# A change to a kernel

A Trainium2 kernel in Tile. Each change is traced through the code before it is run; then its result is given, and at the end why.

## The inputs

From the reference program:

~~~python
D_MODEL = 1024
BATCH = 1
SEQ = 512
DEPTH = 1
GRID_W = 64
CTX_LEN = 256
CHUNK = 64
HG_HEADS = 8
HG_DK = 128
HG_DV = 128
HG_WIDTH = HG_HEADS * HG_DK
MA_INNER = 2 * D_MODEL
MA_HEAD_DIM = 64
MA_HEADS = MA_INNER // MA_HEAD_DIM
MA_GROUPS = 8
MA_STATE = 128
MA_CONV = 5
MA_XB = MA_INNER + MA_GROUPS * MA_STATE
MA_XBC = MA_XB + MA_GROUPS * MA_STATE
PEER_HEADS = 8
PEER_NKEYS = 128
PEER_EXPERTS = PEER_NKEYS * PEER_NKEYS
PEER_TOPK = 16
PEER_DKEY = 256
PEER_BLOCK = 128
DN_ALPHA = (2.0 * DEPTH) ** 0.25
DN_BETA = (8.0 * DEPTH) ** -0.25
LN_EPS = 1e-6
STATE_SIZES = (HG_WIDTH, HG_WIDTH, HG_WIDTH, MA_XB, MA_HEADS, MA_HEADS)
READ_SIZES = (HG_WIDTH, HG_WIDTH, MA_GROUPS * MA_STATE, MA_INNER, D_MODEL, D_MODEL)
STATE_DIM = sum(STATE_SIZES)
IN_DIM = STATE_DIM + sum(READ_SIZES)
kernel_name = 'hybrid_hgrn2_ssd_peer_dit_block'
_first_inputs = setup_inputs
_narrow_inputs = setup_inputs
~~~

The reference program's inputs, by name, type and shape:

~~~text
x: float32 [1, 512, 1024]
c: float32 [1, 1024]
ctx: float32 [1, 256, 1024]
c_ctx: float32 [1024]
w_ada: float32 [1, 1024, 6144]
b_ada: float32 [1, 6144]
w_in: float32 [1, 1024, 13376]
hg_lb_logits: float32 [2, 2, 1024]
hg_norm_w: float32 [1, 128]
ma_conv_w: float32 [1, 4096, 5]
ma_conv_b: float32 [1, 4096]
ma_dt_bias: float32 [1, 2, 32]
ma_a_log: float32 [1, 2, 32]
ma_d: float32 [1, 32]
ma_norm_w: float32 [1, 2048]
w_branch_a: float32 [1, 1024, 1024]
w_branch_b: float32 [1, 2048, 1024]
w_out: float32 [1, 1024, 1024]
ln1_g: float32 [1, 1024]
ln1_b: float32 [1, 1024]
peer_wq: float32 [1, 1024, 2048]
peer_subkeys: float32 [1, 8, 2, 128, 128]
peer_u: float32 [1, 16384, 1024]
peer_v: float32 [1, 16384, 1024]
ln2_g: float32 [1, 1024]
ln2_b: float32 [1, 1024]
~~~

## The kernel

This version passes the check below. Parts that the changes do not touch are left out, as marked.

~~~python
import itertools
import math
from contextlib import ExitStack
import numpy as np
import concourse.bass as bass
import concourse.tile as tile
from concourse import mybir
F32 = mybir.dt.float32
F32R = mybir.dt.float32r
BF = mybir.dt.bfloat16
U8 = mybir.dt.uint8
I32 = mybir.dt.int32
# ... lines 13 to 18 left out
P = 128
D = 1024
KD = 8
T = 512
TT = 4
TC = 256
TA = T + TC
HEADS = 8
GROUPS = 8
EPS = 1e-6
ALPHA = 2.0 ** 0.25
EARLY = 9
NB = 1
HPLAN = ("b", "s", "s", "ss", "s", "ss", "s", "ss")
# ... lines 33 to 39 stand in the diff
    cols = []
    for h in range(HEADS):
        cols += [O_FF + h * P, O_FB + h * P, O_IV + h * P, O_Q + h * P, O_OG + h * P]
    for g in range(GROUPS):
# ... lines 44 to 47 left out
def constants():
    i = np.arange(P)
    a = i[:, None]
    b = i[None, :]
    f = np.float32
    cst = [np.eye(P), a <= b, a >= b, a > b, a < b, np.ones((P, P)), np.broadcast_to(i.astype(f)[None, :], (P, P))]
    return np.ascontiguousarray(np.concatenate([np.asarray(x).astype(f) for x in cst], 1))
C_ID, C_LE, C_GE, C_GT, C_LT, C_ONE, C_IOTA = range(7)
class K:
# ... lines 57 to 59 left out
    def pool(self, name, bufs=1, space=None):
# ... lines 61 to 65 left out
    def setup(self):
        nc, a = self.nc, self.a
        self.cp = self.pool("consts")
        self.st = nc.gpsimd
        self.wp = self.pool("weights")
        self.dram = self.pool("dram", space=DRAM)
        self.pp_cm = self.tc.tile_pool(name="psum", bufs=1, space=PSUM)
        self.pp = self.pp_cm.__enter__()
        cst = self.cp.tile([P, 7, P], F32, name="cst")
# ... lines 75 to 78 left out
        self.ones_r = self.cp.tile([P, P], F32R, name="ones_r")
        nc.vector.tensor_copy(self.ones_r, self.ones)
        self.eps = self.cp.tile([P, 1], F32, name="eps")
# ... lines 82 to 84 left out
    def split(self, hi, lo, src):
        nc = self.nc
        return (nc.scalar.activation(hi, src, AF.Copy),
                nc.vector.tensor_tensor(lo, src, hi.bitcast(F32), op=ALU.subtract))
    def weights(self, src):
        return self.weights_split(*self.weights_load(src))
    def weights_load(self, src):
        w = self.wp.tile([P, KD, P], F32, name="w_raw", bufs=3)
        return w, self.nc.sync.dma_start(w, src)
    def weights_split(self, w, ld):
        wh = self.wp.tile([P, KD, P], F32R, name="w_hi", bufs=2)
        wl = self.wp.tile([P, KD, P], F32R, name="w_lo", bufs=2)
        self.w_ins = (ld,) + self.split(wh, wl, w)
        return wh, wl
    def mm3(self, ps, wts, xh, xl, sl, first=True, last=True, ks=range(KD)):
        nc = self.nc
        wh, wl = wts
        for k in ks:
            h, l = (xh[k][:, sl], xl[k][:, sl]) if isinstance(xh, list) else (xh[:, k, sl], xl[:, k, sl])
            nc.tensor.matmul(ps, lhsT=wh[:, k], rhs=h, start=first and k == ks[0], stop=False)
            nc.tensor.matmul(ps, lhsT=wh[:, k], rhs=l, start=False, stop=False)
            nc.tensor.matmul(ps, lhsT=wl[:, k], rhs=h, start=False, stop=last and k == ks[-1])
    def ada_setup(self):
        nc, a, cp = self.nc, self.a, self.cp
        cc = cp.tile([P, 2, KD], F32, name="cc")
        nc.sync.dma_start(cc, a["cc"])
        nc.scalar.activation(cc, cc, AF.Silu)
        self.cl = cp.tile([P, KD, 32], F32, name="cl")
        for i in range(2):
            nc.vector.tensor_copy(self.cl[:, :, 16 * i:16 * i + 16], cc[:, i].unsqueeze(2).to_broadcast([P, KD, 16]))
        self.bada = cp.tile([P, 48], F32, name="bada")
# ... lines 116 to 120 left out
    def ada_cols(self, blk, row):
        nc = self.nc
        tp = self.ps().rearrange("p (a b c d) -> p a b c d", a=4, b=4, c=2)
        for q in range(4):
            nc.tensor.transpose(tp[:, q].rearrange("p a b c -> p (a b c)"), row[:, q * P:(q + 1) * P], self.ident)
        md = self.cp.tile([P, 2, 4, 4], F32, name=f"mod{blk}")
# ... lines 127 to 130 left out
    def ada_rest(self):
        nc, a = self.nc, self.a
        for blk in (1, 2):
# ... lines 134 to 136 left out
                    w = self.wp.tile([P, D], F32, name="w_raw", bufs=3)
# ... lines 138 to 140 left out
            row = self.cp.tile([P, 512], F32, name=f"ada_row{blk}")
# ... lines 142 to 159 left out
    def ps(self, tag="wk", bufs=6):
        return self.pp.tile([P, 512], F32, name=tag, bufs=bufs)
# ... lines 162 to 167 left out
        for sl in (slice(0, T), slice(T, TA))[:2 if with_ctx else 1]:
            pt = self.ps("mm", 2)[:, :sl.stop - sl.start]
            self.mm3(pt, wts, self.uh, self.ul, sl)
            yield pt
    def tmp(self):
        return self.tpool.tile([P, T], F32, name="tmp", bufs=7)
    def silu_ps(self, dst, ps, n=T):
# ... lines 175 to 177 left out
        nc.scalar.activation(h, ps, AF.Copy, scale=0.5)
        nc.scalar.activation(t, ps, AF.Tanh, scale=0.5)
# ... lines 180 to 192 left out
        nc.scalar.activation(r, ps, AF.Ln, bias=self.eps, scale=1.0 / n)
        nc.scalar.activation(r, r, AF.Exp, scale=-0.5)
        return r
    def hgrn(self):
        nc, a = self.nc, self.a
        with self.tc.tile_pool(name="o", bufs=1, side="right", reuse_waits="tile") as op:
# ... lines 199 to 210 left out
                pa = self.ps("mm", 2)
# ... lines 212 to 215 left out
    def hgrn_heads(self):
        nc, a = self.nc, self.a
        with self.tc.tile_pool(name="hg", bufs=1, reuse_waits="tile") as hp:
# ... lines 219 to 231 left out
            nc.scalar.activation(e, e, AF.Exp)
# ... lines 233 to 239 left out
            cur, before = {}, iter(())
            for _ in self.hgrn_inputs(hp, 0, fm, fa, cur):
                pass
            for h in range(HEADS):
                nxt = {}
                scan = self.hgrn_scan(hp, h, mask, hw, cur)
                if h + 1 < HEADS:
                    plan = zip(HPLAN, self.hgrn_inputs(hp, h + 1, fm, fa, nxt))
                else:
                    self.dt_proj()
                    plan = zip(HLAST, self.gate_b)
# ... lines 251 to 256 stand in the diff
    def hgrn_inputs(self, hp, h, fm, fa, res):
        nc = self.nc
        V, A = nc.vector, nc.scalar
        mul = ALU.mult
        F = hp.tile([P, 2, TA], F32, name="hg_F", bufs=2)
        Kk = hp.tile([P, 2, TA], F32, name="hg_K", bufs=2)
        for d in range(2):
            for n, p in enumerate(self.proj(5 * h + d, True)):
                A.activation(F[:, d, :TC] if n else F[:, d, TC:], p, AF.Tanh, scale=0.5)
                if n == 0:
                    yield
            V.tensor_scalar(F[:, d], F[:, d], fm[:, d, h:h + 1], fa[:, d, h:h + 1], op0=mul, op1=ALU.add)
            V.tensor_scalar(Kk[:, d], F[:, d], -1.0, 1.0, op0=mul, op1=ALU.add)
            yield
        vT = hp.tile([P, TA], F32, name="hg_vT")
        for n, p in enumerate(self.proj(5 * h + 2, True)):
            A.activation(vT[:, :TC] if n else vT[:, TC:], p, AF.Copy)
            if n == 0:
                yield
        v = hp.tile([P, 6, P], F32, name="hg_v", bufs=2)
        for i0, n in ((0, 2), (2, 4)):
# ... lines 278 to 280 left out
            A.activation(v[:, i0:i0 + n], tp[:, :n], AF.Copy)
        yield
# ... lines 283 to 289 left out
    def hgrn_scan(self, hp, h, mask, hw, inputs):
        nc = self.nc
        V, A = nc.vector, nc.scalar
        mul = ALU.mult
# ... lines 294 to 301 left out
        ps = self.ps().rearrange("p (a b) -> p a b", b=P)
# ... lines 303 to 308 left out
        cur, off = F, 0
        for lv in range(9):
# ... lines 311 to 356 left out
            cur, off = nxt, off + nb // 2
# ... lines 358 to 366 left out
        sp = self.ps().rearrange("p (a b) -> p a b", b=P)
# ... lines 368 to 379 left out
        yield
        pr = next(sums)
        r = self.rstd_ps(pr, P)
        o = self.tmp()
        V.tensor_tensor(o, po, r, op=mul)
        V.scalar_tensor_tensor(o, o, hw, sog, op0=mul, op1=mul)
        self.split(self.oh[h], self.ol[h], o)
    def dt_proj(self):
# ... lines 388 to 390 left out
        w = self.wp.tile([P, KD, 64], F32, name="w_raw", bufs=3)
        nc.sync.dma_start(w, a["w_dt"])
        wh = self.wp.tile([P, KD, 64], F32R, name="w_hi", bufs=2)
        wl = self.wp.tile([P, KD, 64], F32R, name="w_lo", bufs=2)
        self.split(wh, wl, w)
        pt, pc = self.ps("mm", 2)[:64], self.ps("mm", 2)[:64, :TC]
        self.mm3(pt, (wh, wl), self.uh, self.ul, slice(0, T))
        self.mm3(pc, (wh, wl), self.uh, self.ul, slice(T, TA))
# ... lines 399 to 402 left out
    def dt_stage(self):
        nc, a = self.nc, self.a
        V, A = nc.vector, nc.scalar
        mul, add = ALU.mult, ALU.add
        sc = self.tpool.tile
        self.wgt = sc([P, 6, 64], F32, name="wgt")
        self.est = sc([P, 5, 2, 32], F32, name="est")
        self.b_scr = self.dram.tile([2, 64, T], F32R, name="b_scr")
        self.l_hl = [sc([64, T], F32R, name=f"l_hl{i}") for i in range(2)]
        with self.tc.tile_pool(name="dt", bufs=1, reuse_waits="tile") as dp:
            col, x = self.dt_col, self.dt_x
            ea = dp.tile([64, 1], F32, name="dt_a")
            A.activation(ea, col[:, 1:2], AF.Exp)
            def t_(nm, dt=F32):
                return dp.tile([64, TA], dt, name="dt_" + nm)
            e, s, y, dt, dA = t_("e"), t_("s"), t_("y"), t_("dt"), t_("dA")
            A.activation(e, x, AF.Abs)
            A.activation(e, e, AF.Exp, scale=-1.0)
# ... lines 421 to 436 left out
            V.copy_predicated(lnd, small, x)
            dtt = dp.tile([P, 6, 64], F32, name="dt_tok")
            dAt = [dp.tile([P, 6, 64], F32, name=f"dA_tok{d}") for d in range(2)]
            for src in (dt, dA):
# ... lines 441 to 443 left out
                if src is dt:
                    A.activation(dtt, tp, AF.Copy)
                else:
                    for d in range(2):
                        V.memset(dAt[d], 0.0)
                        A.activation(dAt[d].rearrange("p c (g d h) -> p (c g) d h", d=2, h=4)[:, :, d],
                                     tp.rearrange("p c (g d h) -> p (c g) d h", d=2, h=4)[:, :, d], AF.Copy)
# ... lines 451 to 455 left out
            A.activation(l.rearrange("p (c t) -> p c t", t=P), lp, AF.Copy)
            self.split(self.l_hl[0], self.l_hl[1], l)
            bias = s[:, :T]
            V.tensor_tensor(bias, lnd[:, TC:], l, op=ALU.subtract)
            b_hl = [dp.tile([64, T], F32R, name=f"b_hl{i}") for i in range(2)]
            self.split(b_hl[0], b_hl[1], bias)
            for i in range(2):
                self.dma_r(self.b_scr[i], b_hl[i])
            wp_ = self.ps()[:, :384].rearrange("p (c n) -> p c n", n=64)
            for c in range(6):
                for d in range(2):
                    nc.tensor.matmul(wp_[:, c], lhsT=self.cst[:, (C_GT, C_LT)[d]], rhs=dAt[d][:, c], start=d == 0, stop=d == 1)
            A.activation(self.wgt, wp_, AF.Exp)
            V.tensor_tensor(self.wgt, self.wgt, dtt, op=mul)
            tp = self.ps()[:, :384]
            for d in range(2):
                nc.tensor.matmul(tp, lhsT=self.ones, rhs=dAt[d].rearrange("p c n -> p (c n)"), start=d == 0, stop=d == 1)
            tp = tp.rearrange("p (c g d h) -> p c g d h", c=6, g=8, d=2)
            A.activation(self.est[:, :, 0].rearrange("p c (g h) -> p c g h", h=4), tp[:, :5, :, 0], AF.Exp)
            for st, c in enumerate((1, 0, 5, 4, 3)):
                A.activation(self.est[:, st, 1].rearrange("p (g h) -> p g h", h=4), tp[:, c, :, 1], AF.Exp)
            self.dump("dt", dt)
            self.dump("wgt", self.wgt)
    def ssd(self):
        nc, a = self.nc, self.a
        V = nc.vector
        with self.tc.tile_pool(name="ssd", bufs=1, reuse_waits="tile") as sp:
            cw = sp.tile([P, 32, 6], F32, name="cw")
            nc.sync.dma_start(cw, a["conv"])
            V.tensor_scalar(cw, cw, 0.5, None, op0=ALU.mult)
            nw = sp.tile([P, 2, 16], F32, name="ma_nw")
            nc.sync.dma_start(nw, a["ma_cols"])
            LH = [sp.tile([24, 8, P], F32R, name=f"LH{i}") for i in range(2)]
            RH = [sp.tile([24, T], F32R, name=f"RH{i}") for i in range(2)]
            ES = sp.tile([24, 4, P], F32R, name="ES")
            for q in range(4):
                st = self.tmp()[:24]
                nc.sync.dma_start(st, a["ssd_sel"][:, q * T:(q + 1) * T])
                if q < 2:
                    dst = [LH[i][:, 4 * q:4 * q + 4].rearrange("p a b -> p (a b)") for i in range(2)]
                else:
# ... lines 497 to 506 stand in the diff
                V.memset(pads[i], 0.0)
                V.memset(padc[i], 0.0)
            self.yz = self.dram.tile([16, P, T], F32, name="yz_scr")
            cnt = [0]
            def conv(idx, ch, dst, with_ctx):
# ... lines 512 to 514 left out
                for n, p in enumerate(self.proj(idx, with_ctx)):
                    tok = n == 0
                    if tok:
                        nc.scalar.activation(pd[:, :, 2:10].rearrange("p w r -> p r w"),
                                             p.rearrange("p (r w) -> p r w", r=8), AF.Copy)
                    else:
                        nc.scalar.activation(pcx[:, 2:2 + TC], p, AF.Copy)
# ... lines 522 to 525 left out
                    ac = part(self.tmp())
# ... lines 527 to 529 left out
                    th = part(self.tmp())
                    nc.scalar.activation(th, ac, AF.Tanh)
                    V.scalar_tensor_tensor(part(dst[:, -T:] if tok else dst), th, 1.0, ac, op0=ALU.add, op1=ALU.mult)
                    yield
            gates = itertools.chain(self.gates_a(), self.gate_b)
            cur, before = {}, iter(())
            for _ in self.ssd_inputs(sp, 0, conv, cur):
# ... lines 537 to 543 stand in the diff
                    plan = zip(LAST, gates)
# ... lines 545 to 550 stand in the diff
        self.yz_cm = self.tc.tile_pool(name="yz", bufs=1, side="right", reuse_waits="tile")
        yzp = self.yz_cm.__enter__()
        self.yzt = [[yzp.tile([P, KD, T], F32R, name=f"yz{i}{j}") for j in range(2)] for i in range(2)]
        def load_yz(k):
            w = self.wp.tile([P, 2, T], F32, name="w_raw", bufs=3)
            nc.sync.dma_start(w, self.yz[k:k + 2].rearrange("k p t -> p k t"))
            self.split(*(y[k // 8][:, k % 8:k % 8 + 2] for y in self.yzt), w)
        k = 0
        for _ in gates:
# ... lines 560 to 565 left out
    def gates_a(self):
        nc = self.nc
        for j in range(8):
            y = self.tmp()
            nc.sync.dma_start(y, self.ya[j])
            t = self.tmp()
            nc.scalar.activation(t, next(self.proj(88 + 2 * j, False)), AF.Tanh, scale=0.5)
            nc.vector.scalar_tensor_tensor(t, t, 1.0, y, op0=ALU.add, op1=ALU.mult)
            self.st.dma_start(self.gab[0, j], t)
            yield
    def gates_b(self):
        for j in range(8):
            t = self.tmp()
            self.nc.scalar.activation(t, next(self.proj(89 + 2 * j, False)), AF.Tanh, scale=0.5)
            self.st.dma_start(self.gab[1, j], t)
            yield
    def ssd_inputs(self, sp, g, conv, res):
        nc = self.nc
        V, A = nc.vector, nc.scalar
        mul, add = ALU.mult, ALU.add
        base = 40 + 6 * g
        xs = []
        for j in range(2):
            xs.append(sp.tile([P, TA], F32, name="xs", bufs=4))
            yield from conv(base + j, 2 * g + j, xs[j], True)
        B = sp.tile([P, TA], F32, name="Bc", bufs=2)
        yield from conv(base + 2, 16 + g, B, True)
        C = sp.tile([P, T], F32, name="Cc", bufs=2)
        z = []
        res.update(xs=xs, B=B, C=C, z=z)
        yield from conv(base + 3, 24 + g, C, False)
        for j in range(2):
            pz = next(self.proj(base + 4 + j, False))
            zz = sp.tile([P, T], F32, name="z", bufs=4)
            h, t = self.tmp(), self.tmp()
            pv = pz.rearrange("p (r w) -> p r w", r=8)
            A.activation(h.rearrange("p (w r) -> p r w", r=8), pv, AF.Copy, scale=0.5)
            A.activation(t.rearrange("p (w r) -> p r w", r=8), pv, AF.Tanh, scale=0.5)
# ... lines 604 to 610 stand in the diff
        xs, B, C, z = (inputs[k] for k in ("xs", "B", "C", "z"))
        for i in range(2):
            self.dma_r(RH[8 * i:8 * i + 8], self.l_hl[i][8 * g:8 * g + 8])
            self.dma_r(LH[16 + 4 * i:20 + 4 * i], self.b_scr[i, 8 * g:8 * g + 8].rearrange("p (c s) -> c p s", s=P))
        xt = sp.tile([P, 6, 256], F32, name="x_tok")
        for j in range(2):
            for i0, n in ((0, 2), (2, 4)):
# ... lines 618 to 620 left out
                A.activation(xt[:, i0:i0 + n, j * P:(j + 1) * P], tp[:, :n], AF.Copy)
        bt = sp.tile([P, 6, P], F32, name="B_tok")
        for i0, n in ((0, 2), (2, 4)):
# ... lines 624 to 626 left out
            A.activation(bt[:, i0:i0 + n], tp[:, :n], AF.Copy)
        yield
        xw = [sp.tile([P, 6, 256], F32, name=f"xw{d}") for d in range(2)]
        for d, c0, c1 in ((0, 0, 2), (1, 0, 2), (0, 2, 5), (1, 3, 6)):
            w = self.wgt[:, c0:c1, 8 * g + 4 * d:8 * g + 4 * d + 4].unsqueeze(3).to_broadcast([P, c1 - c0, 4, 64])
            V.tensor_tensor(xw[d][:, c0:c1].rearrange("p c (h n) -> p c h n", n=64),
                            xt[:, c0:c1].rearrange("p c (h n) -> p c h n", n=64), w, op=mul)
        hs = sp.tile([P, 5, 2, 256], F32, name="h_st")
        for st in range(5):
            ps = self.ps().rearrange("p (a b) -> p a b", b=256)
            for d, c in ((0, st), (1, (1, 0, 5, 4, 3)[st])):
                nc.tensor.matmul(ps[:, d], lhsT=bt[:, c], rhs=xw[d][:, c], start=True, stop=True)
            if st == 0:
                A.activation(hs[:, 0], ps, AF.Copy)
            else:
                w = self.est[:, st, :, 4 * g:4 * g + 4].unsqueeze(3).to_broadcast([P, 2, 4, 64])
                V.tensor_tensor(hs[:, st].rearrange("p d (h n) -> p d h n", n=64),
                                hs[:, st - 1].rearrange("p d (h n) -> p d h n", n=64), w, op=mul)
                V.tensor_tensor(hs[:, st], hs[:, st], ps, op=add)
        yield
        cbp = self.ps().rearrange("p (a b) -> p a b", b=P)
# ... lines 648 to 671 stand in the diff
        for j in range(2):
            if j:
                Ms = scores(j)
            yield
            yi = self.ps()
            for c in range(4):
                for hh in range(2):
# ... lines 679 to 684 stand in the diff
                nc.tensor.matmul(pe, lhsT=ES[:, 2 * d + j], rhs=RH, start=True, stop=True)
                E = self.tmp()
                A.activation(E, pe, AF.Exp)
                pi = self.ps()
                for c in range(4):
                    nc.tensor.matmul(pi[:, c * P:(c + 1) * P],
                                     lhsT=hs[:, 1 + (3 - c if d else c), d, j * P:(j + 1) * P],
                                     rhs=C[:, c * P:(c + 1) * P], start=True, stop=True)
                V.tensor_tensor(E, E, pi, op=mul)
                td.append(E)
            V.tensor_tensor(td[0], td[0], td[1], op=add)
            V.tensor_tensor(td[0], td[0], yi, op=add)
            y = self.tmp()
            V.scalar_tensor_tensor(y, xs[j][:, TC:], nw[:, 1, 2 * g + j:2 * g + j + 1], td[0], op0=mul, op1=add)
            if g == 0 and j == 0:
                self.dump("y0", y)
            V.tensor_tensor(z[j], y, z[j], op=mul)
            ys.append(z[j])
            yield
        sq = [self.tmp() for _ in ys]
# ... lines 705 to 708 left out
        yield
        r = self.rstd_ps(next(sums), 256)
        for j in range(2):
            i = 2 * g + j
            V.scalar_tensor_tensor(ys[j], ys[j], nw[:, 0, i:i + 1], r, op0=mul, op1=mul)
            self.st.dma_start(self.yz[i], ys[j])
            if "yz" in self.dbg:
                nc.sync.dma_start(self.dbg["yz"][i], ys[j])
    def merge(self):
        nc, a, tc = self.nc, self.a, self.tc
        V, A = nc.vector, nc.scalar
        mul, add, sub = ALU.mult, ALU.add, ALU.subtract
        self.tp_cm.__exit__(None, None, None)
        with ExitStack() as rs:
            gm = rs.enter_context(tc.tile_pool(name="gm", bufs=1, reuse_waits="tile"))
            g_t = gm.tile([P, D], F32, name="g_row")
            self.gate_row(2, g_t)
            self.g2 = self.dram.tile([P, D], F32, name="g2_scr")
# ... lines 727 to 735 left out
                    w = self.wp.tile([P, 4, 256], F32, name="w_raw", bufs=3)
# ... lines 737 to 740 left out
                pb = self.ps("mm", 2)
# ... lines 742 to 758 left out
            po = rs.enter_context(tc.tile_pool(name="post", bufs=1, side="right", reuse_waits="tile"))
            wo.append([po.tile([P, KD, 256], F32R, name=f"wo{i}") for i in range(2)])
            load_wo(3)
            row = {}
            for nm in ("ln1_g", "ln1_b"):
                row[nm] = po.tile([P, D], F32, name=nm)
                nc.sync.dma_start(row[nm], a[nm].to_broadcast([P, D]))
            self.x1 = self.dram.tile([TT, P, D], F32, name="x1_scr")
            xs, zs = [], []
            for i in range(TT):
                xs.append(po.tile([P, D], F32, name="x_in", bufs=4))
                nc.sync.dma_start(xs[i], a["x"][i * P:(i + 1) * P])
                A.activation(xs[i], xs[i], AF.Copy, scale=ALPHA)
            def out_proj(i, qs):
                for q in qs:
                    ps = self.ps("mm", 2)[:, :256]
# ... lines 775 to 778 left out
                    sl = slice(q * 256, (q + 1) * 256)
                    t = po.tile([P, 256], F32, name="g_mix", bufs=2)
                    V.tensor_tensor(t, ps, self.g1[:, sl], op=mul)
                    nc.gpsimd.tensor_tensor(xs[i][:, sl], xs[i][:, sl], t, op=add)
            self.acts = self.dram.tile([P, P, T], F32, name="act_scr")
            def tail(*tiles):
                z = [xs[i] for i in tiles]
                self.norm(po, [(x, x) for x in z], row["ln1_g"], row["ln1_b"])
                xn = [po.tile([P, D], F32, name="xn", bufs=2) for _ in z]
                self.norm(po, list(zip(z, xn)))
                for n, i in enumerate(tiles):
                    self.st.dma_start(self.x1[i], z[n])
                    if "x1" in self.dbg:
                        nc.sync.dma_start(self.dbg["x1"][i], z[n])
                    self.modulated_T(po, xn[n], self.uh, self.ul, self.sc2, self.sh2, slice(i * P, (i + 1) * P))
# ... lines 794 to 797 left out
            for i in (2, 3):
                out_proj(i, (0,))
            out_proj(2, (1, 2, 3))
            tail(0)
            out_proj(3, (1, 2, 3))
            tail(1)
            for e in range(EARLY):
                self.u_tile(e, slice(0, 256), gt()[:, :256])
            with tc.issue_after(self.n_ins[1].ins):
                tail(2, 3)
            self.dump("u2h", self.uh.bitcast(F32))
            self.dump("u2l", self.ul.bitcast(F32))
    def u_tile(self, e, sl, act):
        wts = self.weights(self.a["u"][e])
        ps = self.ps("mm", 2)[:, sl]
        self.mm3(ps, wts, self.uh, self.ul, sl)
        self.nc.scalar.activation(act, ps, AF.Gelu)
        self.st.dma_start(self.acts[e, :, sl], act)
    def route(self, pp, iT):
        nc, a = self.nc, self.a
        V, A = nc.vector, nc.scalar
        mul, add = ALU.mult, ALU.add
        sk = pp.tile([P, 16, P], F32, name="subk")
        nc.sync.dma_start(sk, a["subk"])
        s = [pp.tile([P, 16, P], F32, name=f"s{i}") for i in range(TT)]
        for n in range(16):
            wts = self.weights(a["wq"][n])
            pq = self.ps("mm", 2)
            self.mm3(pq, wts, self.uh, self.ul, slice(0, T))
            q = pp.tile([P, T], F32, name="q", bufs=2)
            A.activation(q, pq, AF.Copy)
            pc = self.ps().rearrange("p (a b) -> p a b", b=P)
            for i in range(TT):
                nc.tensor.matmul(pc[:, i], lhsT=q[:, i * P:(i + 1) * P], rhs=sk[:, n], start=True, stop=True)
            for i in range(TT):
                A.activation(s[i][:, n], pc[:, i], AF.Copy)
# ... lines 834 to 840 stand in the diff
            V.match_replace(src, val[:, :8], src, -3.0e38)
            V.max(val[:, 8:], src)
            V.max_index(idx[:, 8:], val[:, 8:], src)
        yield
        for i in range(TT):
            v = pp.tile([P, 8, 2, 16], F32, name="tk_v", bufs=2)
            ix = pp.tile([P, 8, 2, 16], U32, name="tk_i", bufs=2)
            for n in range(16):
                top16(s[i][:, n], v[:, n // 2, n % 2], ix[:, n // 2, n % 2])
                if n % 3 == 2:
                    yield
            xf = pp.tile([P, 8, 2, 16], F32, name="tk_f", bufs=2)
            V.tensor_copy(xf, ix)
            cand = big()
            V.tensor_tensor(cand.rearrange("p h (a b) -> p h a b", b=16), v[:, :, 0].unsqueeze(3).to_broadcast([P, 8, 16, 16]),
                            v[:, :, 1].unsqueeze(2).to_broadcast([P, 8, 16, 16]), op=add)
            tv = pp.tile([P, 8, 16], F32, name="tk_tv", bufs=2)
            pos = pp.tile([P, 8, 16], U32, name="tk_pos", bufs=2)
            for h in range(8):
                top16(cand[:, h], tv[:, h], pos[:, h])
                if h % 2 == 1:
                    yield
            top, tv = tv, pp.tile([P, 8, 16], F32, name="tk_e", bufs=2)
            V.tensor_tensor(tv, top, top[:, :, 0:1].to_broadcast([P, 8, 16]), op=ALU.subtract)
            A.activation(tv, tv, AF.Exp)
            sm = pp.tile([P, 8], F32, name="tk_sm", bufs=2)
# ... lines 867 to 870 left out
            for j in range(2):
# ... lines 872 to 884 left out
                sel = pp.tile([P, 8, 16], F32, name="tk_sel", bufs=4)
# ... lines 886 to 905 left out
    def gates(self, gp, iT):
        nc = self.nc
        V, A = nc.vector, nc.scalar
# ... lines 909 to 911 left out
        for i in range(TT):
            stage = gp.tile([P, P, P], F32, name="stage")
            for t0 in range(0, P, 8):
# ... lines 915 to 917 left out
                def hot(nm):
                    return gp.tile([P, 4, P, 2], BF, name=nm, bufs=2)
# ... lines 920 to 925 left out
                for b in range(2):
# ... lines 927 to 932 left out
                    A.activation(stage[:, :, t1:t1 + 4].rearrange("p i t -> p t i"), ps, AF.Copy)
                yield
            for q in range(4):
                self.st.dma_start(self.G[i, :, 32 * q:32 * q + 32], stage[:, 32 * q:32 * q + 32])
    def peer(self):
        nc, a, tc = self.nc, self.a, self.tc
        V, A = nc.vector, nc.scalar
        self.G = self.dram.tile([TT, P, P, P], F32, name="G_scr")
        acts = self.acts
        vo = self.pool("v_ops")
        with tc.tile_pool(name="peer", bufs=1, reuse_waits="tile") as cp:
            iT = [cp.tile([P, T], BF, name=f"iT{j}") for j in range(5)]
# ... lines 945 to 951 stand in the diff
                    yield
            us = u_stage()
            with tc.tile_pool(name="route", bufs=1, reuse_waits="tile") as pp:
                rt = self.route(pp, iT)
                next(rt)
                for _ in rt:
                    next(us)
            with tc.tile_pool(name="gates", bufs=1, reuse_waits="tile") as gp:
                for n, _ in enumerate(self.gates(gp, iT)):
                    if n % 2:
                        next(us)
                for _ in us:
                    pass
        self.pp_cm.__exit__(None, None, None)
        mul, add, sub = ALU.mult, ALU.add, ALU.subtract
# ... lines 967 to 989 stand in the diff
                    n = e - P + NT
                    if n < 6:
                        vh, vl = (x.rearrange("p a b -> p (a b)")[:, n * D:(n + 1) * D].rearrange("p (a b) -> p a b", b=P)
                                  for x in (self.uh, self.ul))
                    else:
                        vh, vl = (vp.tile([P, KD, P], F32R, name=f"v_late{i}{n}") for i in range(2))
                    self.split(vh, vl, w)
                else:
                    vh, vl = self.weights(a["v"][e])
                return wh, wl, vh.rearrange("p a b -> p (a b)"), vl.rearrange("p a b -> p (a b)")
            def accum(e, i, wh, wl, vh, vl, js=(0, 1)):
                ts = slice(i * P, (i + 1) * P)
                for n, (w, v) in enumerate(((wh, vh), (wh, vl), (wl, vh))):
# ... lines 1003 to 1005 left out
            for e in range(P - NT):
                with ExitStack() as late:
                    if e < 2:
                        for ins in self.u_ins:
                            late.enter_context(tc.issue_after(ins.ins))
# ... lines 1011 to 1020 stand in the diff
                z = zs[i]
                for j in range(2):
                    for e in range(P - NT, P):
                        accum(e, i, *ops[e - P + NT], (j,))
                    sl = slice(j * 512, (j + 1) * 512)
                    t = vp.tile([P, T], F32, name="g_ffn", bufs=2)
                    V.tensor_tensor(t, acc[i][j], g2[:, sl], op=mul)
                    V.tensor_tensor(z[:, sl], z[:, sl], t, op=add)
                self.norm(vp, [(z, z)], row["ln2_g"], row["ln2_b"], 512)
                for j in range(2):
                    sl = slice(j * 512, (j + 1) * 512)
                    nc.sync.dma_start(self.out[i * P:(i + 1) * P, sl], z[:, sl])
    def norm(self, pool, xs, gain=None, shift=None, chunk=D):
        V = self.nc.vector
        mul, add = ALU.mult, ALU.add
        def col(nm, n=1):
            return [pool.tile([P, n], F32, name=nm, bufs=4) for _ in xs]
        st, mv, r, v, t, nb = col("ln_st", 12), col("ln_mv", 2), col("ln_r"), col("ln_v"), col("ln_t"), col("ln_nb")
        N = range(len(xs))
        parts = [slice(c, c + chunk) for c in range(0, D, chunk)]
# ... lines 1041 to 1087 left out
    def front(self):
        nc, a = self.nc, self.a
        V, A = nc.vector, nc.scalar
# ... lines 1091 to 1094 left out
        self.tp_cm = self.tc.tile_pool(name="tmp", bufs=1, reuse_waits="tile")
# ... lines 1096 to 1099 left out
        with self.tc.tile_pool(name="front", bufs=1, reuse_waits="tile") as fp:
            wv = a["w_ada"][:, :2 * D].rearrange("(k p) (j h c) -> h k p j c", p=P, j=2, h=2)
            xs, ws = [], [[], []]
            def load_x(src):
                xs.append(fp.tile([P, D], F32, name="x_in", bufs=6))
                nc.sync.dma_start(xs[-1], src)
            def load_ada(h):
                for k in range(KD):
                    ws[h].append(fp.tile([P, 2, 512], F32, name="ada_w", bufs=12))
# ... lines 1109 to 1132 left out
            def modulation(h):
                row = fp.tile([P, 256], F32, name="ada_row", bufs=2)
# ... lines 1135 to 1144 left out
            def modulate(h, n):
                sl = (slice(0, T), slice(T, TA))[n]
# ... lines 1147 to 1159 left out
            out = [(self.ps("mm", 2), self.ps()[:, :TC]) for _ in range(2)]
# ... lines 1161 to 1178 left out
def emit(tc, a, out, dbg=None, stop=None, skip=()):
    with ExitStack() as ctx:
        k = K(ctx, tc, a, out, dbg)
        for st in ST:
            if st not in skip:
                getattr(k, st)()
            if st == stop:
                return
def hg_masks():
    s = np.arange(P)[:, None]
    t = np.arange(P)[None, :]
    m = [((s >> (l + 1)) == (t >> (l + 1))) & ((s >> l) != (t >> l)) for l in range(7)]
    return np.ascontiguousarray(np.concatenate(m, 1).astype(np.int32))
def ssd_consts():
    sel = np.zeros((24, 2048), np.float32)
    lh = sel[:, :1024].reshape(24, 8, P)
    rh = sel[:, 1024:1536].reshape(24, 4, P)
    es = sel[:, 1536:].reshape(24, 4, P)
    for hl in range(2):
        for d in range(2):
            for h in range(4):
                row = hl * 8 + d * 4 + h
                lh[row, d * 4 + h] = 1.0
                es[row, d * 2 + h // 2, (h % 2) * 64:(h % 2) * 64 + 64] = 1.0
        for c in range(4):
# ... lines 1204 to 1211 stand in the diff
    return np.ascontiguousarray(np.stack([v[:, :, o:o + n] for o in cols]))
def c_(x):
    return np.ascontiguousarray(x)
def layout(x, c, ctx, c_ctx, w_ada, b_ada, w_in, hg_lb_logits, hg_norm_w,
           ma_conv_w, ma_conv_b, ma_dt_bias, ma_a_log, ma_d, ma_norm_w,
           w_branch_a, w_branch_b, w_out, ln1_g, ln1_b,
           peer_wq, peer_subkeys, peer_u, peer_v, ln2_g, ln2_b):
# ... lines 1219 to 1221 left out
    d["cc"] = c_(np.stack([c[0].reshape(KD, P).T, c_ctx.reshape(KD, P).T], 1))
# ... lines 1223 to 1227 left out
    d["hg_w"] = c_(hg_norm_w.reshape(P, 1))
    d["hg_mask"] = hg_masks()
    rows = np.arange(64).reshape(2, GROUPS, 4).transpose(1, 0, 2).reshape(64)
    d["w_dt"] = c_(blocks(w_in[0], [O_DT], 64)[0][:, :, rows])
# ... lines 1232 to 1238 stand in the diff
    d["w_out"] = c_(blocks(w_out[0], range(0, D, 256), 256).reshape(4, P, 2, 4, 256).transpose(0, 2, 1, 3, 4))
    d["ln1_g"], d["ln1_b"] = c_(ln1_g), c_(ln1_b)
    d["ln2_g"], d["ln2_b"] = c_(ln2_g), c_(ln2_b)
    d["wq"] = blocks(peer_wq[0], range(0, 2 * D, P))
# ... lines 1243 to 1247 left out
def kernel(**inputs):
    import concourse.bacc as bacc
    from concourse.bass_utils import run_bass_kernel_spmd
    arrays = layout(**{k: np.asarray(v) for k, v in inputs.items()})
# ... lines 1252 to 1254 left out
    out = nc.dram_tensor("out", (T, D), F32, kind="ExternalOutput").ap()
# ... lines 1256 to 1258 left out
    return r.results[0]["out"].reshape(1, T, D)
~~~

## The check

Each version is built for the chip and then run in the instruction-level simulator with its race detector on. The run must end, and the outputs must be finite and agree with the reference within bounds. A version can fail by a data race, a semaphore race, a deadlock, NaN or inf, wrong values, a read of memory that it has not written, or a refusal by the build. The simulator fills memory that was never written with NaN and refuses most reads of bytes that still belong to an earlier tile. Tile gives a tile its slot at its first write; tiles of one tag take their slots in the order in which the code first writes them, while other ready work may be reordered; a deadlock over slots is found when the kernel is built.

## Change 1, to the kernel above

~~~diff
--- before.py
+++ after.py
@@ -33,7 +33,6 @@
 HLAST = ("bss", "sss", "sss", "ss")
 PLAN = ("b", "bs", "s", "", "bs", "", "s", "", "s")
 LAST = ("bs", "bs", "bs", "s", "s", "s")
-NEG = -1e30
 O_FF, O_FB, O_IV, O_XH, O_B, O_DT = 0, 1024, 2048, 3072, 5120, 6144
 O_Q, O_OG, O_C, O_Z, O_GA, O_GB = 6208, 7232, 8256, 9280, 11328, 12352
 def w_in_blocks():
@@ -251,6 +250,8 @@
                 for steps, _ in plan:
                     for c in steps:
                         next(before if c == "b" else scan, None)
+                for _ in before:
+                    pass
                 cur, before = nxt, scan
             for _ in before:
                 pass
@@ -497,10 +498,10 @@
                     dst = RH if q == 2 else [ES.rearrange("p a b -> p (a b)")]
                 for d in dst:
                     V.tensor_copy(d, st)
-            ng = self.tmp()[:, :3 * P]
-            nc.sync.dma_start(ng, a["neg"])
-            neg = sp.tile([P, 3, P], BF, name="neg")
-            V.tensor_copy(neg.rearrange("p a b -> p (a b)"), ng)
+            ng = self.tmp()[:, :2 * P]
+            nc.sync.dma_start(ng, a["tri"])
+            tri = sp.tile([P, 2, P], BF, name="tri")
+            V.tensor_copy(tri.rearrange("p a b -> p (a b)"), ng)
             pads = [sp.tile([P, 64, 12], F32, name=f"pad{i}") for i in range(2)]
             padc = [sp.tile([P, TC + 4], F32, name=f"padc{i}") for i in range(2)]
             for i in range(2):
@@ -537,7 +538,7 @@
                 pass
             for g in range(GROUPS):
                 nxt = {}
-                scan = self.ssd_group(sp, g, cur, LH[g % 2], RH[g % 2], ES, neg, nw)
+                scan = self.ssd_group(sp, g, cur, LH[g % 2], RH[g % 2], ES, tri, nw)
                 if g + 1 < GROUPS:
                     plan = zip(PLAN, self.ssd_inputs(sp, g + 1, conv, nxt))
                 else:
@@ -545,6 +546,8 @@
                 for steps, _ in plan:
                     for c in steps:
                         next(before if c == "b" else scan, None)
+                for _ in before:
+                    pass
                 cur, before = nxt, scan
             for _ in before:
                 pass
@@ -604,7 +607,7 @@
             V.scalar_tensor_tensor(zz, t, 1.0, h, op0=add, op1=mul)
             z.append(zz)
             yield
-    def ssd_group(self, sp, g, inputs, LH, RH, ES, neg, nw):
+    def ssd_group(self, sp, g, inputs, LH, RH, ES, tri, nw):
         nc = self.nc
         V, A = nc.vector, nc.scalar
         mul, add = ALU.mult, ALU.add
@@ -648,24 +651,22 @@
         for c in range(4):
             nc.tensor.matmul(cbp[:, c], lhsT=B[:, TC + c * P:TC + (c + 1) * P], rhs=C[:, c * P:(c + 1) * P],
                              start=True, stop=True)
-        cb = sp.tile([P, T], F32, name="CB")
-        A.activation(cb.rearrange("p (a b) -> p a b", b=P), cbp, AF.Copy)
+        cb = [sp.tile([P, 4, P], F32, name=f"CB{d}") for d in range(2)]
+        for d in range(2):
+            V.tensor_tensor(cb[d], cbp, tri[:, d:d + 1].to_broadcast([P, 4, P]), op=mul)
         def scores(j):
             Ms = []
             for hh in range(2):
                 L = []
                 for d in range(2):
                     ps = self.ps()
-                    nc.tensor.matmul(ps, lhsT=LH[:, 4 * d + 2 * j + hh], rhs=RH, start=True, stop=False)
-                    nc.tensor.matmul(ps.rearrange("p (a b) -> p a b", b=P), lhsT=neg[:, 2],
-                                     rhs=neg[:, d:d + 1].to_broadcast([P, 4, P]), start=False, stop=True)
-                    le = sp.tile([P, T], F32, name="Lm", bufs=4)
+                    nc.tensor.matmul(ps, lhsT=LH[:, 4 * d + 2 * j + hh], rhs=RH, start=True, stop=True)
+                    le = sp.tile([P, T], F32, name="Lm", bufs=5)
                     A.activation(le, ps, AF.Exp)
+                    V.scalar_tensor_tensor(le, le, 3e38, cb[d].rearrange("p a b -> p (a b)"), op0=ALU.min, op1=mul)
                     L.append(le)
-                M = sp.tile([P, T], F32, name="Mm", bufs=2)
-                V.tensor_tensor(M, L[0], L[1], op=add)
-                V.tensor_tensor(M, M, cb, op=mul)
-                Ms.append(M)
+                V.tensor_tensor(L[0], L[0], L[1], op=add)
+                Ms.append(L[0])
             return Ms
         Ms = scores(0)
         ys = []
@@ -679,6 +680,7 @@
                     nc.tensor.matmul(yi[64 * hh:64 * hh + 64, c * P:(c + 1) * P],
                                      lhsT=xt[:, 2 + c, (2 * j + hh) * 64:(2 * j + hh) * 64 + 64],
                                      rhs=Ms[hh][:, c * P:(c + 1) * P], start=True, stop=True)
+            yield
             td = []
             for d in range(2):
                 pe = self.ps()
@@ -834,7 +836,7 @@
         iota = pp.tile([P, 16, 16], BF, name="iota16")
         V.tensor_copy(iota, self.cst[:, C_IOTA, :16].unsqueeze(2).to_broadcast([P, 16, 16]))
         def big():
-            return pp.tile([P, 8, 256], F32, name="big", bufs=2)
+            return pp.tile([P, 8, 256], F32, name="big")
         def top16(src, val, idx):
             V.max(val[:, :8], src)
             V.max_index(idx[:, :8], val[:, :8], src)
@@ -945,7 +947,7 @@
             def u_stage():
                 for e in range(P):
                     sl = slice(256 if e < EARLY else 0, T)
-                    act = cp.tile([P, T], F32, name="act", bufs=6)[:, sl]
+                    act = cp.tile([P, T], F32, name="act", bufs=4)[:, sl]
                     self.u_tile(e, sl, act)
                     if e == P - 5:
                         self.u_ins = self.w_ins
@@ -967,23 +969,25 @@
         NT = 8
         with tc.tile_pool(name="vst", bufs=1, reuse_waits="tile") as vp, \
                 tc.tile_pool(name="v_ps", bufs=1, space=PSUM, reuse_waits="tile") as pp:
+            zs = [vp.tile([P, D], F32, name=f"x1_{i}") for i in range(TT)]
             g2 = vp.tile([P, D], F32, name="g2")
-            nc.sync.dma_start(g2, self.g2)
-            row = {}
-            for nm in ("ln2_g", "ln2_b"):
-                row[nm] = vp.tile([P, D], F32, name=nm)
-                nc.sync.dma_start(row[nm], a[nm].to_broadcast([P, D]))
+            row = {nm: vp.tile([P, D], F32, name=nm) for nm in ("ln2_g", "ln2_b")}
             acc = [[pp.tile([P, T], F32, name=f"acc{i}{j}") for j in range(2)] for i in range(TT)]
+            def gated(e):
+                at = vo.tile([P, 2, T], F32, name="at", bufs=2)
+                nc.sync.dma_start(at, acts[e:e + 2].rearrange("e p t -> p e t"))
+                g = vo.tile([P, TT, 2, P], F32, name="g", bufs=2)
+                nc.sync.dma_start(g, self.G[:, :, e:e + 2].rearrange("i p e t -> p i e t"))
+                av = at.rearrange("p e (i t) -> p e i t", t=P)
+                V.tensor_tensor(av, av, g.rearrange("p i e t -> p e i t"), op=mul)
+                return at
             def operands(e):
                 late = e >= P - NT
-                at = vo.tile([P, T], F32, name="at", bufs=2)
-                nc.sync.dma_start(at, acts[e])
-                g = vo.tile([P, TT, P], F32, name="g", bufs=2)
-                nc.sync.dma_start(g, self.G[:, :, e].rearrange("i p t -> p i t"))
-                V.tensor_tensor(at, at, g.rearrange("p i t -> p (i t)"), op=mul)
-                wh = (vp if late else vo).tile([P, T], F32R, name="Wh_l" if late else "Wh", bufs=NT if late else 2)
-                wl = (vp if late else vo).tile([P, T], F32R, name="Wl_l" if late else "Wl", bufs=NT if late else 2)
-                self.split(wh, wl, at)
+                if e % 2 == 0:
+                    self.gated = gated(e)
+                wh, wl = ((vp if late else vo).tile([P, T], F32R, name=nm + "_l" * late, bufs=NT if late else 2)
+                          for nm in ("Wh", "Wl"))
+                self.split(wh, wl, self.gated[:, e % 2])
                 if late:
                     w = self.wp.tile([P, KD, P], F32, name="w_raw", bufs=3)
                     nc.sync.dma_start(w, a["v"][e])
@@ -1011,10 +1015,11 @@
                     op = operands(e)
                 for i in range(TT):
                     accum(e, i, *op)
+            nc.sync.dma_start(g2, self.g2)
+            for nm in row:
+                nc.sync.dma_start(row[nm], a[nm].to_broadcast([P, D]))
             ops = [operands(e) for e in range(P - NT, P)]
-            zs = []
             for i in range(TT):
-                zs.append(vp.tile([P, D], F32, name=f"x1_{i}"))
                 nc.sync.dma_start(zs[i], self.x1[i])
                 A.activation(zs[i], zs[i], AF.Copy, scale=ALPHA)
             for i in range(TT):
@@ -1204,8 +1209,8 @@
             rh[16 + hl * 4 + c, c] = 1.0
     s = np.arange(P)[:, None]
     t = np.arange(P)[None, :]
-    neg = [np.where(s <= t, 0.0, NEG), np.where(s >= t, 0.0, NEG), np.eye(P)]
-    return sel, np.ascontiguousarray(np.concatenate(neg, 1).astype(np.float32))
+    tri = [s <= t, s >= t]
+    return sel, np.ascontiguousarray(np.concatenate(tri, 1).astype(np.float32))
 def blocks(w, cols, n=P):
     k = w.shape[0] // P
     v = w.reshape(k, P, w.shape[1]).transpose(1, 0, 2)
@@ -1232,7 +1237,7 @@
     d["dt_col"] = c_(np.stack([ma_dt_bias[0].reshape(64)[rows], ma_a_log[0].reshape(64)[rows]], 1))
     d["conv"] = c_(np.concatenate([ma_conv_w[0].reshape(32, P, 5), ma_conv_b[0].reshape(32, P, 1)], 2).transpose(1, 0, 2))
     d["ma_cols"] = c_(np.stack([ma_norm_w[0].reshape(16, P).T, np.repeat(ma_d[0], 64).reshape(16, P).T], 1))
-    d["ssd_sel"], d["neg"] = ssd_consts()
+    d["ssd_sel"], d["tri"] = ssd_consts()
     cols = [j * P for j in range(8)]
     d["w_a"] = blocks(w_branch_a[0], cols)
     d["w_b"] = c_(blocks(w_branch_b[0], cols).reshape(8, P, 2, KD, P).transpose(0, 2, 1, 3, 4).reshape(16, P, KD, P))
~~~

### Trace

**Step 1. The hunks in order.**
- `NEG` is deleted. `ssd_consts` now builds `tri` (two 0/1 masks), and `d["tri"]` replaces `d["neg"]`.
- HGRN group loop: `for _ in before: pass` is added ahead of `cur, before = nxt, scan`.
- `ssd`: `ng` shrinks to 256 columns, and `tri` is [P,2,P] BF in place of `neg` [P,3,P].
- SSD group loop: the same drain of `before`.
- `ssd_group`: `cb` becomes two tiles, `CB0` and `CB1`, written by VectorE from PSUM `cbp`. The mask matmul and tag `Mm` go, `Lm` goes from 4 to 5 slots, and a clamp-and-multiply is added.
- `ssd_group`, j loop: a new `yield` after the `yi` matmuls.
- `route`: `big` goes from 2 slots to the pool's 1. `u_stage`: `act` goes from 6 to 4.
- `peer`: `zs`, `g2` and `row` tiles are created early and loaded late. `at` and `g` carry two experts each.

**Step 2. Names and constants.** `tri = [s <= t, s >= t]` concatenates to [128, 256]. `ng = self.tmp()[:, :2 * P]` is 256 wide, and `tri.rearrange("p a b -> p (a b)")` is 256 wide. The call passes `tri` and the signature takes `tri`. No printed line still reads `neg` or `NEG`.

**Step 3. HGRN drain.** `before` is an earlier scan. If it is already exhausted the loop does nothing; otherwise it only finishes the trace of the earlier head ahead of the next one. The lines inside `hgrn_scan` that would give its yield count are left out. No fault shows in the printed lines.

**Step 4. The new score arithmetic.** Can removal of the -1e30 mask put NaN into M? For masked positions `le = exp(...)` may be large or inf. `scalar_tensor_tensor(le, le, 3e38, cb[d]..., op0=ALU.min, op1=mul)` first bounds it at 3e38, which is finite in fp32, and then multiplies by `cb[d]`, which is `cbp * 0` there. The product is 0. Kept positions multiply by CB as before, so L0*CB + L1*CB equals the old M. An inf could stand in `le` between two instructions; whether that alone counts is not decided by any printed line.

Legality: `V.tensor_tensor(cb[d], cbp, tri...)` has one PSUM input and one SBUF input, within the Trainium skill's rule on the PSUM page of at most one PSUM tensor input for VectorE. The output is fp32 in SBUF. The clamp reads only SBUF.

**Step 5. `Lm` slots.** `scores(0)` makes four `Lm` tiles. The two `L[1]` tiles end at their adds; the two `L[0]` tiles are kept as `Ms` until the `yi` matmuls. `scores(1)` is traced after those matmuls for j=0. The next group's `scores(0)` depends on where the old group's `yi` for j=1 stands, so the yields need counting.

**Step 6. Yields against the plan.** Yields of `ssd_group` now: 1 after `bt`, 2 after `hs`, 3 before `yi` j=0, 4 after `yi` j=0 (new), 5 end of j=0, 6 after `scores(1)`, 7 after `yi` j=1 (new), 8 end of j=1, 9 after `sq`; a tenth `next` finishes it.

`PLAN = ("b", "bs", "s", "", "bs", "", "s", "", "s")` has five `s` and three `b`. `ssd_inputs` yields 2+2+2+1+1+1 = 9 times, which matches the nine entries.

In group 0, `scan` gets five steps and stops at yield 5. With seven yields the same five steps had gone through `scores(1)`, so the first `b` then traced all of the j=1 body. That body now lies across two later steps. The drain guarantees completion, but only at the end of the plan.

**Step 7. Group 1, walked by entry.** `before` is group 0 at yield 5.
- Entry 0, "b": group 0 runs `scores(1)` and reaches yield 6.
- Entry 1, "bs": `b` makes `yi` for j=1 (tag `wk`), writes it and stops at yield 7. Then `s`: group 1 fills `xt` and `bt`. Old `xt` was last read by that `yi`, so its slot comes free.
- Entry 2, "s": group 1 traces `xw` and then `hs = sp.tile([P, 5, 2, 256], F32, name="h_st")`.
- Entry 3, "": inputs only.
- Entry 4, "bs": `b` traces group 0's j=1 body with `pe`, `pi` and `lhsT=hs[:, 1 + (3 - c if d else c), d, j * P:(j + 1) * P]`.

Question: can group 1's `hs` get a slot at entry 2? Pool `ssd` is opened with `bufs=1`, and `h_st` has no override. The one slot belongs to group 0's `hs` until all its readers finish, and the j=1 `pi` matmuls are still readers. So group 1's first write, `A.activation(hs[:, 0], ps, AF.Copy)`, waits for instructions traced at entry 4. That alone is not a cycle, because other ready work may overtake; it depends on what those readers need.

**Step 8. PSUM slots.** `def ps(self, tag="wk", bufs=6)` gives six `wk` slots, first written in code order. Code order from entry 1:
- `yi` (group 0, j=1): its reader is `V.tensor_tensor(td[0], td[0], yi, op=add)`, which comes after both `pi` products. One slot is held.
- Transposes for `xt` and `bt`: copied out by ACT and freed.
- Five `ps` tiles, st 0 to 4, in the `hs` loop. Their matmuls need only `bt` and `xw`, so all can be written. st 0 is freed by the copy into `hs[:, 0]`, which waits for the `h_st` slot. st 1 to 4 are freed by `V.tensor_tensor(hs[:, st], hs[:, st], ps, op=add)`, and each needs `hs[:, st - 1]`, so all wait on st 0.
- `pe` at entry 4 is the next `wk` tile, since `proj` uses tag `mm`.

Held: 1 + 5 = 6 of 6. `pe` has no slot and, by tag order, cannot go ahead of the five. `pi` comes after `pe`.

The cycle: group 1's `hs` copy waits for group 0's `hs`; that is held by the j=1 `pi` matmuls; those wait for `wk` slots; those are held by `yi` (waiting for `pi`) and five `ps` tiles (waiting for the `hs` copy). Reordering of ready work opens nothing, because each link is a slot or a data dependency.

Without the new yield after `yi`, the body from `yi` to the end of j=1 was traced in one `next`, so neither `yi` nor the old `hs` outlived it.

**Step 9. Remaining places.**
- Space: `CB` +2 KiB, `Lm` +2 KiB, `Mm` -4 KiB, mask -256 B. In the route phase, `at` and `g` add 8 KiB while `act` and `big` give back 12 KiB. No growth.
- `gated(e)` runs on even `e`, and odd `e` reads half 1 of the same tile. P - NT = 120 is even, so pairs stay whole. G's pairs are rearranged to `p e i t` to match `av`.
- `g2` and `row` are loaded before the final loop reads them.
- `big` at one slot: lines 872 to 884 are left out, so its overlap with `cand` stays open.

**Step 10. Weighing.** The slot cycle at group 1's `hs` is forced by the printed counts on every schedule and should be found while the kernel is being built, before any value is computed. The possible inf in `le` and the unseen use of `big` rank below it. The forecast is a deadlock over slots.

Verdict before the run: it deadlocks (chance of passing: 4 in 100).

### Result

The version deadlocked.

~~~text
DeadlockException: Deadlock detected!
Tile h_st_6011 (needed by I-6015, InstActivation from kernel.py::643) is waiting for a slot of tag 'h_st' (without tag= or offset=, a tile's tag is its name) of pool 'ssd' (bufs=1); all of that tag's slots are held by h_st_5501.
Tile xs_5963 (needed by I-6004, InstTensorScalarPtr from kernel.py::533) is waiting for a slot of tag 'xs' (without tag= or offset=, a tile's tag is its name) of pool 'ssd' (bufs=4); all of that tag's slots are held by xs_5070, xs_5340, xs_5453, xs_5819.
Tile wk_6113 (needed by I-6114, InstMatmult from kernel.py::687) is waiting for a slot of tag 'wk' (without tag= or offset=, a tile's tag is its name) of pool 'psum' (bufs=6); all of that tag's slots are held by wk_5918, wk_6012, wk_6016, wk_6021, wk_6026, wk_6031.
Tile mm_6380 (needed by I-6381, InstMatmult from kernel.py::103) is waiting for a slot of tag 'mm' (without tag= or offset=, a tile's tag is its name) of pool 'psum' (bufs=2); all of that tag's slots are held by mm_6261, mm_6298.
Tile w_hi_6628 (needed by I-6630, InstActivation from kernel.py::86) is waiting for a slot of tag 'w_hi' (without tag= or offset=, a tile's tag is its name) of pool 'weights' (bufs=2); all of that tag's slots are held by w_hi_6376, w_hi_6520.
Tile w_raw_6846 (needed by I-6847, InstDMACopy from kernel.py::92) is waiting for a slot of tag 'w_raw' (without tag= or offset=, a tile's tag is its name) of pool 'weights' (bufs=3); all of that tag's slots are held by w_raw_6626, w_raw_6759, w_raw_6809.
If the tiles on a line above must be live at the same time, raise bufs= for their tag or give some of them another tag.
  line 1261, in kernel: with tile.TileContext(nc) as tc:
~~~

## Trying a fix

Steps 7 and 8 found it: `h_st_6011` waits for `h_st_5501`, `wk_6113` is the `pe` tile, and its six holders are `yi` (`wk_5918`) and the five state products. `LAST` repeats the order, so both schedules must trace the old j=1 body before the new `hs`.

~~~diff
--- before.py
+++ after.py
@@ -32,6 +32,6 @@
 HPLAN = ("b", "s", "s", "ss", "s", "ss", "s", "ss")
 HLAST = ("bss", "sss", "sss", "ss")
-PLAN = ("b", "bs", "s", "", "bs", "", "s", "", "s")
-LAST = ("bs", "bs", "bs", "s", "s", "s")
+PLAN = ("bb", "bbs", "s", "", "bs", "", "s", "", "s")
+LAST = ("bbs", "bbs", "bs", "s", "s", "s")
 O_FF, O_FB, O_IV, O_XH, O_B, O_DT = 0, 1024, 2048, 3072, 5120, 6144
 O_Q, O_OG, O_C, O_Z, O_GA, O_GB = 6208, 7232, 8256, 9280, 11328, 12352
~~~

From yield 5, entries 0 and 1 now reach yield 9, so every read of the old `hs` and `yi` is traced before the new state products; the fifth `b` finishes the group. `LAST` does the same before its second `s`. The added yield stays. The j=0 body now falls after later input steps, which use `mm` and `tmp`, not `wk`. Left-out uses of `big` and the untested PEER changes remain the main risk. Chance of passing: 77 in 100.

The patched version produced NaN or inf.

~~~text
NonfiniteError: dt.float32@wk_5617_set:[[512, 128], [1, 512]]_acted has 9095 nonfinite elements, 13.87786865234375%
~~~

### A second try, on top of the first

The deadlock is gone: this version builds and computes, and a fault that it hid now shows. The message counts 9095 nonfinite elements, 13.88% of 128 by 512, in an activated result of `wk_5617`. Its number follows `h_st_5501`, so it is likely a score tile of `scores(0)`. Without the -1e30 mask, `A.activation(le, ps, AF.Exp)` also takes masked positions, where the difference of cumulative decays is positive and passes the fp32 limit near 88.7. The clamp at 3e38 runs one instruction too late. Step 4 left this open. A repair must bound the exponent before `Exp` without touching kept positions, whose exponent is the log of dt plus a decay of at most zero. A bound of 80 does both, and the later product needs no clamp.

~~~diff
--- before.py
+++ after.py
@@ -663,6 +663,7 @@
                     nc.tensor.matmul(ps, lhsT=LH[:, 4 * d + 2 * j + hh], rhs=RH, start=True, stop=True)
                     le = sp.tile([P, T], F32, name="Lm", bufs=5)
-                    A.activation(le, ps, AF.Exp)
-                    V.scalar_tensor_tensor(le, le, 3e38, cb[d].rearrange("p a b -> p (a b)"), op0=ALU.min, op1=mul)
+                    V.tensor_scalar(le, ps, 80.0, None, op0=ALU.min)
+                    A.activation(le, le, AF.Exp)
+                    V.tensor_tensor(le, le, cb[d].rearrange("p a b -> p (a b)"), op=mul)
                     L.append(le)
                 V.tensor_tensor(L[0], L[0], L[1], op=add)
~~~

The largest exponential is about 5.5e34, finite in fp32, and the zero of `tri` in `cb[d]` turns it into zero. Kept scores are unchanged unless dt exceeds e to the 80. The minimum has one PSUM input, and no slot or tile is added; `ps` is released by VectorE instead of ScalarE. The first run stopped inside this phase, so the HGRN order had already computed, while the new PEER pairing of experts and late loads are still unproven. Chance of passing: 85 in 100.

The patched version passed the check.

The patched version passed in the simulator; it was not run on a chip. The first patch removes the slot cycle, with the new `yield` kept. The second answers the check's refusal of a nonfinite result: by the printed arithmetic the old clamp already turned an inf into 3e38 and the zero of `tri` turned that into zero, so no wrong output is shown, and it mainly quiets the check. The second try's sentence that the HGRN order had already computed when the first run stopped holds for the first patched run, not for the unpatched one: that run stopped in the build, before any value was computed. The values behind the HGRN drain rest on the final pass. Given up are, in `PLAN`, the split of the old j=1 body around the next group's `xt` and `bt` (in `LAST` the patched order has that split), and the clamp fused with the product, now a separate minimum. That kept exponents stay below 80 rests on left-out lines; the pass supports it for these inputs. No other place needs mending. No run tested the PEER hunks alone.

## Why change 1 failed

The rule, from the message and the stated check: slots of a tag are taken in code order, and one is freed only after its tile's last access. Before the change no `yield` stood between `yi` and the `pi` products, so a single `next` traced the last readers of both `yi` and the old `hs`. The order of the plan protected the one `h_st` slot.

The second run showed another rule: the check refuses a nonfinite result of an activation, even where a later instruction would bound it and multiply it by zero. The -1e30 added to masked scores in PSUM had kept `Exp` finite there. With that matmul gone, the bound has to stand on the exponent, ahead of `Exp`.

On a chip. The build stops while the instructions are being ordered, so no program exists and nothing reaches a chip.

The trace in hindsight. The forecast of a deadlock was right. Steps 6 to 8 decided it, and their counts recheck: nine input yields, nine group yields, five `s` and three `b`. Step 8 did not name the `xs` wait.

Step 4 left open whether an inf in `le` counts, and step 10 ranked it below the cycle. The first try's run decided it: the inf fails the check.

Step 9 says "No growth." That holds for the listed SSD tiles (-256 B) and for the route phase (+8 KiB against -12 KiB). With the gates pool open `big` is gone, so the sum is +8 - 4 = +4 KiB; in the final `vst` phase `act` is gone too, so `at` and `g` leave +8 KiB. The patched version keeps those sizes, and they fit.

Step 3, and `big` in step 9, rested on left-out lines. The patched version keeps the HGRN drain and `big` at one slot, and it passed.

To carry over. When a `yield` is added inside an interleaved generator, recount which step of the plan traces each tile's last reader. Where a later group's write to a one-slot tag is traced before that reader, check whether the reader, or what it depends on, needs a slot held by tiles that wait for that write; if so, the build deadlocks. When a mask moves from before an exponential to after it and masked exponents can overflow, bound the exponent first: under this check an inf fails even if the next instruction would remove it.
